# A change to a kernel

A Trainium2 kernel in Tile. Each change is traced through the code before it is run; then its result is given, and at the end why.

## The inputs

From the reference program:

~~~python
D_MODEL = 1024
BATCH = 1
SEQ = 256
DEPTH = 2
GRID_W = 64
CTX_LEN = 256
HEAD_DIM = 64
AXIS_DIM = HEAD_DIM // 2
ROPE_THETA = 10000.0
EPS = 1e-6
Q_BLOCK = 128
N_MOD = 6
GLA_HEADS = 4
GLA_DK = 64
GLA_DV = 128
GLA_GATE_RANK = 16
GLA_GATE_NORM = 16.0
GLA_CHUNK = 64
ATT_HEADS = 8
ATT_KV_HEADS = 2
SWA_HEADS = 16
SWA_KV_HEADS = 2
SWA_WINDOW = 128
MOE_GROUPS = 4
MOE_EXPERTS_PER_GROUP = 4
MOE_TOPK = 2
D_EXPERT = 256
EVEN_WIDTHS = (GLA_HEADS * GLA_DK, GLA_HEADS * GLA_DK, GLA_HEADS * GLA_DV, GLA_HEADS * GLA_DV,
               2 * GLA_GATE_RANK, ATT_HEADS * HEAD_DIM, ATT_KV_HEADS * HEAD_DIM, ATT_KV_HEADS * HEAD_DIM)
EVEN_IN = sum(EVEN_WIDTHS)
EVEN_MIX = GLA_HEADS * GLA_DV + ATT_HEADS * HEAD_DIM
ODD_Q = SWA_HEADS * HEAD_DIM
ODD_KV = SWA_KV_HEADS * HEAD_DIM
ODD_IN = ODD_Q + 2 * ODD_KV
ODD_MIX = ODD_Q
N_EVEN = (DEPTH + 1) // 2
N_ODD = DEPTH // 2
DEPTH_2 = 4
N_MIXERS = 4
RMS_EPS = 1e-6
NEG_INF = -1e30
TINY = 1e-30
A_HEADS = D_MODEL // HEAD_DIM
def setup_inputs(seed=0):
    out = dict(first_inputs(seed))
    for name, value in second_inputs(seed + 1).items():
        if name != "x":
            out[name + "_2"] = value
    return out
def setup_inputs(seed=0):
    import zlib
    import numpy as np
    out = dict(_drawn_inputs(seed))
    spreads = {}
    factors = {'norm_mix': 2.797,
     'gla_gate_b': 2.914,
     'gla_out_norm': 5.802,
     'att_q_norm': 8.0,
     'att_k_norm': 8.0,
     'swa_sink': 8.0,
     'swa_q_norm': 8.0,
     'swa_k_norm': 8.0,
     'router_group_b': 55.698,
     'router_expert_b': 18.489,
     'a_cmp_pos_k_2': 14.43,
     'b_sub_gain_2': 29.808,
     'norm_ffn': 3.551,
     'norm_post_2': 4.157}
    for name, (base, spread) in spreads.items():
        noise = np.random.default_rng([zlib.crc32(name.encode()), seed]).standard_normal(out[name].shape)
        drawn = base * np.exp(spread * noise) if base else spread * noise
        out[name] = jnp.asarray(drawn.astype(out[name].dtype))
    for name, factor in factors.items():
        out[name] = (out[name] * factor).astype(out[name].dtype)
    return out
~~~

## The kernel

This version passes the check below. Parts that the changes do not touch are left out, as marked.

~~~python
# ... lines 1 to 3 stand in the diff
import concourse.bass as bass
import concourse.bacc as bacc
import concourse.tile as tile
from concourse import mybir
F32 = mybir.dt.float32
F32R = mybir.dt.float32r
BF16 = mybir.dt.bfloat16
I32 = mybir.dt.int32
AF = mybir.ActivationFunctionType
ALU = mybir.AluOpType
PSUM = bass.MemoryType.PSUM
DRAM = bass.MemoryType.DRAM
S = 256
D = 1024
KT = 8
EPS = 1e-6
MASKED = -1e35
PATTERNS = ((128, 1), (512, 4), (2048, 16))
def alibi(n):
    return [float(np.float32(2.0 ** (-8.0 * (i + 1) / n))) for i in range(n)]
def constants():
    q = np.arange(128)
    groups = {}
    def group(name, **parts):
        off, at = 0, {}
        for n, a in parts.items():
            at[n] = (off, a.shape[1])
            off += a.shape[1]
        groups["k_" + name] = (np.concatenate([np.asarray(a, np.float32) for a in parts.values()], axis=1), at)
# ... lines 33 to 39 left out
    group("all", ident=np.eye(128), two=(q[:, None] % 32 == np.arange(2)[None, :]) * 1.0)
# ... lines 41 to 61 left out
    group("gla", upto=(q[:, None] <= q[None, :]) / 16.0, **{"from": (q[:, None] >= q[None, :]) / 16.0}, **lvs)
# ... lines 63 to 79 left out
class K:
    def __init__(self, ctx, tc, A, groups):
        self.tc, self.nc, self.A, self.groups = tc, tc.nc, A, groups
# ... lines 83 to 111 left out
    def c(self, name):
        return self.cs[name]
    def psum(self, tag, bufs):
        return self.ps.tile([128, 512], F32, name="ps_" + tag, tag=tag, bufs=bufs)
    def mm(self):
        return self.psum("mm", 2)
    def pss(self):
        return self.psum("s", 3)
    def pst(self):
        return self.psum("t", 2)
    def pso(self):
        return self.psum("o", 1)
    def columns(self, pool, names):
        nc = self.nc
        out = {}
        total = sum(ap.shape[0] for _, ap in names)
# ... lines 128 to 137 left out
        pt = self.pst()
        nc.tensor.transpose(pt[:, :128], rows, self.ident)
        cols = pool.tile([128, 128], F32, name="cols_" + names[0][0])
        nc.vector.tensor_copy(cols, pt[:, :128])
        self.cc_all = cols
        return {k: cols[:, r:r + n] for k, (r, n) in out.items()}
    def wload(self, src, kt=KT):
        n = src.shape[1]
        t = self.wraw.tile([128, 2048], F32, name="w", tag="w")
        v = t[:, :kt * n].rearrange("p (k n) -> p k n", k=kt)
        self.nc.sync.dma_start(v, src.rearrange("(k p) n -> p k n", p=128))
        return v
    def split(self, raw):
# ... lines 151 to 154 left out
        for i in range(0, kt, per):
# ... lines 156 to 158 left out
            nc.scalar.copy(hv, raw[:, i:i + c])
# ... lines 160 to 163 left out
    def wsplit(self, src, kt=KT):
        return self.split(self.wload(src, kt))
# ... lines 166 to 179 left out
    def rstd(self, pool, sq, n):
# ... lines 181 to 185 left out
        part = pool.tile([128, n], F32, name="st_part", tag="st_part")
        nc.vector.tensor_copy(part, p[:, :n])
        p2 = self.pst()
        nc.tensor.matmul(p2[:, :n], self.onesD, part, start=True, stop=True)
# ... lines 190 to 201 left out
    def pre(self, pool, h, gain):
# ... lines 203 to 210 left out
        for k in range(KT):
            nc.vector.scalar_tensor_tensor(u[:, k], h[:, k], gain[:, k:k + 1], r, op0=ALU.mult, op1=ALU.mult)
            nc.scalar.copy(uh[:, k], u[:, k])
# ... lines 214 to 231 left out
    def split_ps(self, hi, lo, p, scale=1.0):
        nc = self.nc
        if scale == 1.0:
            nc.scalar.copy(hi, p)
# ... lines 236 to 244 left out
    def softmax_causal(self, pool, ps, bias, e, mx, sm):
        nc = self.nc
        sb = pool.tile([128, 384], F32, name="sb", tag="sb")
        for t, (o, n) in enumerate(((0, 128), (128, 256))):
            nc.vector.tensor_tensor_reduce(sb[:, o:o + n], ps[:, t, :n], bias[:, o:o + n], scale=-1.0,
                                           scalar=3e38, op0=ALU.add, op1=ALU.min, accum_out=mx[:, t:t + 1])
        for t, (o, n) in enumerate(((0, 128), (128, 256))):
            nc.scalar.activation(e[:, o:o + n], sb[:, o:o + n], AF.Exp, bias=mx[:, t:t + 1], scale=-1.0,
                                 accum_out=sm[:, t:t + 1])
    def turn_causal(self, pool, a):
# ... lines 255 to 260 left out
        nc.scalar.copy(at, p[:, :384])
        return at
    def diff(self, h, gpre, gpost):
        nc, A = self.nc, self.A
# ... lines 265 to 268 left out
        with ExitStack() as ctx:
# ... lines 270 to 283 left out
            nc.scalar.dma_start(sg, A["b_sub_gain_2"][0].unsqueeze(1))
            nc.vector.tensor_scalar_mul(sg, sg, 1.0 - lam0)
            self.constant(pool, "causal")
            u, _ = self.pre(pool, h, gpre)
# ... lines 288 to 295 left out
            for c in range(4):
# ... lines 297 to 308 left out
                for m in range(2):
# ... lines 310 to 315 left out
                    for mp in range(2):
                        r = slice(64 * mp, 64 * mp + 64)
# ... lines 318 to 322 left out
                        self.softmax_causal(wk, pv, bias, e[:, mp], mx[:, 2 * mp:2 * mp + 2], sm[:, 2 * mp:2 * mp + 2])
# ... lines 324 to 336 left out
                    nc.scalar.copy(o[:, hd], po[:, :256])
            oh = pool.tile([128, KT, S], F32R, name="oh")
            ol = pool.tile([128, KT, S], F32R, name="ol")
            for c in range(4):
# ... lines 341 to 356 left out
                nc.scalar.copy(hv, ov)
                nc.vector.tensor_sub(ol[:, 2 * c:2 * c + 2].rearrange("p m n -> p (m n)"), ov, hv.bitcast(F32))
            self.out_proj(pool, h, oh, ol, w_out, gpost)
    def values(self, w_in, col, n, x, v):
        for c in range(n // 256):
            w = self.wsplit(w_in[:, col + 256 * c:col + 256 * c + 256])
# ... lines 363 to 366 left out
    def gate_split(self, wk, w_in, col, x, o, oh, ol):
        nc = self.nc
        for c in range(4):
            w = self.wsplit(w_in[:, col + 256 * c:col + 256 * c + 256])
# ... lines 371 to 379 left out
            nc.scalar.copy(hv, ov)
# ... lines 381 to 388 left out
    def dilated(self, h, gpre, gpost):
        nc, A = self.nc, self.A
# ... lines 391 to 393 left out
        with ExitStack() as ctx:
# ... lines 395 to 397 left out
            u, _ = self.pre(pool, h, gpre)
# ... lines 399 to 406 left out
            for hd in range(H):
# ... lines 408 to 427 left out
                nc.vector.tensor_sub(lse, lse, top[:, None, :].to_broadcast([128, G, 2]))
# ... lines 429 to 431 left out
                nc.vector.tensor_mul(sm, sm, top[:, None, :].to_broadcast([128, G, 2]))
# ... lines 433 to 447 left out
                nc.scalar.copy(o[:, 2 * hd:2 * hd + 2], po.rearrange("p (m n) -> p m n", m=2))
# ... lines 449 to 452 left out
    def stick(self, h, gpre, gpost):
        nc, A = self.nc, self.A
        w_in, w_out = A["d_w_in_2"][0], A["d_w_out_2"][0]
        with ExitStack() as ctx:
# ... lines 457 to 459 left out
            u, _ = self.pre(pool, h, gpre)
# ... lines 461 to 463 left out
            before = self.c("before")[:, None, :].to_broadcast([128, 2, 128])
            minus = self.c("minus")[:, None, :].to_broadcast([128, 2, 128])
# ... lines 466 to 468 left out
            for c in range(4):
# ... lines 470 to 476 left out
                for m in range(2):
                    po = self.pso()
                    for half in range(2):
# ... lines 480 to 484 left out
                        nc.scalar.copy(l, ps[:, :384])
# ... lines 486 to 504 left out
                    nc.scalar.copy(o[:, 2 * c + m], po[:, :256])
# ... lines 506 to 509 left out
    def nsa(self, h, gpre, gpost):
        nc, A = self.nc, self.A
        w_in, w_out = A["a_w_in_2"][0], A["a_w_out_2"][0]
        slopes = alibi(16)
        with ExitStack() as ctx:
# ... lines 515 to 530 left out
            for i, (key, base) in enumerate((("k", 1024), ("v", 1280))):
# ... lines 532 to 537 left out
                for half in range(2):
                    src = pv[64 * half:64 * half + 64]
                    nc.scalar.copy(k2[0:64, half::2, :], src)
                    nc.vector.tensor_copy(k2[64:128, half::2, 0:255], src[:, :, 1:256])
# ... lines 542 to 544 left out
                for g in range(4):
                    view = k2[:, g, :].rearrange("p (n j e) -> p j n e", j=8, e=2)
                    for hf in range(2):
                        nc.gpsimd.tensor_add(x[:, 8 * hf:8 * hf + 8, g, 0:15], view[:, :, hf:hf + 15, 0],
                                             pos[key][:, 8 * hf:8 * hf + 8].unsqueeze(2).to_broadcast([128, 8, 15]))
                X.append(x)
            ph = self.pss()
            for half in range(2):
                wv = [self.wload(A[n][0][1024 * half:1024 * half + 1024, :]) for n in ("a_cmp_w1_k_2", "a_cmp_w1_v_2")]
# ... lines 554 to 566 left out
            pt = self.pst()
            for f in range(2):
                nc.tensor.transpose(pt[:, 128 * f:128 * f + 128], hid[:, 128 * f:128 * f + 128], self.ident)
            hT = wk.tile([128, 2, 128], F32, name="hT", tag="bias")
            nc.vector.tensor_copy(hT, pt[:, :256].rearrange("p (f n) -> p f n", f=2))
# ... lines 572 to 590 left out
            for base, off in ((1536, 16 + S), (2048, 16)):
# ... lines 592 to 596 left out
                for half in range(2):
                    src = pv[64 * half:64 * half + 64]
                    for dst in range(2):
                        dp = slice(64 * dst, 64 * dst + 64)
                        hv, lv = KH[dp, half::2, off:off + S], KL[dp, half::2, off:off + S]
                        nc.scalar.copy(hv, src)
                        nc.vector.tensor_sub(lv, src, hv.bitcast(F32))
            self.values(w_in, 1792, 256, u, vsw[:, 0])
            self.values(w_in, 2304, 256, u, vsw[:, 1])
            wg = self.wload(w_in[:, 2560:2608])
# ... lines 607 to 616 left out
            for g in range(4):
# ... lines 618 to 624 left out
                for hh in range(4):
# ... lines 626 to 642 left out
                    sb = wk.tile([128, 384], F32, name="sbw", tag="sb")
                    for t, (of, pf, n) in enumerate(((0, 16, 128), (128, 160, 256))):
                        nc.vector.tensor_tensor_reduce(sb[:, of:of + n], ps[:, pf:pf + n], bias[:, of:of + n], scale=-1.0,
                                                       scalar=3e38, op0=ALU.add, op1=ALU.min,
                                                       accum_out=mx[:, 1, hh, t:t + 1])
                    for t, (of, n) in enumerate(((0, 128), (128, 256))):
                        nc.scalar.activation(e[:, 1, of:of + n], sb[:, of:of + n], AF.Exp, bias=mx[:, 1, hh, t:t + 1],
# ... lines 650 to 652 left out
                nc.vector.tensor_sub(sc, sc, cm.unsqueeze(3).to_broadcast([128, 2, 4, 16]))
                nc.scalar.activation(sc, sc, AF.Exp)
                nc.vector.tensor_mul(sc, sc, cmpm.unsqueeze(2).to_broadcast([128, 2, 4, 16]))
# ... lines 656 to 659 left out
                nc.vector.tensor_mul(sc, sc, cm.unsqueeze(3).to_broadcast([128, 2, 4, 16]))
# ... lines 661 to 668 left out
                for m in range(2):
# ... lines 670 to 683 left out
                    nc.scalar.copy(o[:, 2 * g + m], po[:, :256])
# ... lines 685 to 688 left out
    def start(self, pool):
        nc, A = self.nc, self.A
        self.x = self.res.tile([128, KT, S], F32, name="xT")
        self.cx = pool.tile([128, KT, S], F32, name="cxT")
        with self.pool("st", 2) as st:
            cc = self.columns(st, [("c", A["c"].rearrange("b (k p) -> (b k) p", p=128)),
                                   ("x", A["c_ctx"].rearrange("(k p) -> k p", p=128))])
            sg = st.tile([128, 16], F32, name="sg")
            both = self.cc_all
            self.sigmoid(sg, both[:, :16])
            self.cond = pool.tile([128, KT, 32], F32, name="cond")
            nc.gpsimd.memset(self.cond, 0.0)
            for i in range(2):
                nc.vector.tensor_mul(self.cond[:, :, i], both[:, 8 * i:8 * i + 8], sg[:, 8 * i:8 * i + 8])
            for src, dst in ((A["x"][0], self.x), (A["ctx"][0], self.cx)):
                for t in range(2):
                    row = st.tile([128, D], F32, name="row", tag="row")
                    nc.scalar.dma_start(row, src[128 * t:128 * t + 128, :])
                    for b in range(2):
                        p = self.pst()
                        for k in range(4):
                            c0 = 128 * (4 * b + k)
# ... lines 711 to 736 stand in the diff
    def modulate(self, pool, src, gs, shift, i, hi=None, lo=None, full=None):
        nc = self.nc
        sq = pool.tile([128, KT, S], F32, name="sq", tag="sq")
        for k in range(KT):
            nc.scalar.square(sq[:, k], src[:, k])
        r = self.rstd(pool, lambda k: sq[:, k], S)
        for k in range(KT):
            nc.vector.scalar_tensor_tensor(sq[:, k], src[:, k], gs[:, k, i:i + 1], r, op0=ALU.mult, op1=ALU.mult)
            b = shift[:, k, i:i + 1]
            if full is not None:
                nc.scalar.activation(full[:, k], sq[:, k], AF.Identity, bias=b)
            else:
                nc.scalar.activation(hi[:, k], sq[:, k], AF.Identity, bias=b)
                nc.vector.scalar_tensor_tensor(lo[:, k], sq[:, k], b, hi[:, k].bitcast(F32), op0=ALU.add, op1=ALU.subtract)
    def twice(self, pool, src, name):
        t = pool.tile([128, 1], F32, name=name)
        for hf in range(2):
            self.nc.scalar.dma_start(t[64 * hf:64 * hf + 64, :], src.unsqueeze(1))
        return t
    def norm_rope(self, wk, ps, n, gain, lat, tag):
        nc = self.nc
        sq = wk.tile([128, n], F32, name="nsq", tag="nsq", bufs=1)
# ... lines 759 to 767 left out
            nc.vector.stream_shuffle(sw, v, [(i + 16) % 32 for i in range(32)])
            nc.gpsimd.tensor_mul(sw, sw, self.c("sin"))
            nc.vector.tensor_mul(v, v, self.c("cos"))
            nc.vector.tensor_add(v, v, sw)
        return qn
    def dup_split(self, kn, KH, KL):
        nc = self.nc
        for g in range(2):
            src = slice(64 * g, 64 * g + 64)
            for dst in range(2):
                nc.scalar.copy(KH[64 * dst:64 * dst + 64, g], kn[src])
            for dst in range(2):
                nc.vector.tensor_sub(KL[64 * dst:64 * dst + 64, g], kn[src], KH[src, g].bitcast(F32))
    def turn(self, wk, a, kts):
        nc = self.nc
        at = wk.tile([128, kts, S], F32, name="atk", tag="atk")
        for b in range(kts // 2):
            p = self.pst()
            for j in range(2):
                kt = 2 * b + j
                for t in range(2):
                    o = 256 * j + 128 * t
                    nc.tensor.transpose(p[:, o:o + 128], a(t)[:, 128 * kt:128 * kt + 128], self.ident)
# ... lines 791 to 804 stand in the diff
                hl = hp.tile([128, KT, 512], F32R, name="hl")
                u = (hh, hl)
                with self.pool("em", 1) as tp:
                    for i, src in ((1, self.cx), (0, self.x)):
                        sl = slice(256 * i, 256 * i + 256)
# ... lines 810 to 817 stand in the diff
                ol = op.tile([128, KT, 512], F32R, name="ol")
                for k in (4, 5, 6, 7, 0, 1, 2, 3):
                    nc.scalar.copy(oh[:, k], o[:, k])
                    nc.vector.tensor_sub(ol[:, k], o[:, k], oh[:, k].bitcast(F32))
                for c in range(4):
                    w = self.wsplit(w_out[:, 256 * c:256 * c + 256])
                    for m in range(2):
                        k = 2 * c + m
                        p = self.mm()
                        self.gemm_cm(p, w, m, (oh, ol))
                        for i, dst in ((0, self.x), (1, self.cx)):
                            nc.vector.scalar_tensor_tensor(dst[:, k], p[:, 256 * i:256 * i + 256], gate[:, k, i:i + 1],
                                                           dst[:, k], op0=ALU.mult, op1=ALU.add)
    def even_attention(self, w_in, u, o):
        nc, A = self.nc, self.A
        with ExitStack() as ctx:
            pool = ctx.enter_context(self.pool("ea", 1))
            wk = ctx.enter_context(self.pool("ew", 2))
            self.constant(pool, "rope")
            gq = self.twice(pool, A["att_q_norm"][0], "gq")
            gk = self.twice(pool, A["att_k_norm"][0], "gk")
            KH = pool.tile([128, 2, 512], F32R, name="KH")
            KL = pool.tile([128, 2, 512], F32R, name="KL")
# ... lines 841 to 851 left out
            for c in range(2):
                w = self.wsplit(w_in[:, 1568 + 256 * c:1568 + 256 * c + 256])
                for m in range(2):
# ... lines 855 to 862 left out
                    for st, key0, kts in ((0, 0, 4), (1, 256, 2)):
                        po = self.pso()
                        for half in range(2):
                            r = slice(64 * half, 64 * half + 64)
                            n = 128 * kts
                            e = wk.tile([128, 2, n], F32, name="e", tag="e")
                            mx = wk.tile([128, 2], F32, name="mx", tag="mx")
                            sm = wk.tile([128, 2], F32, name="sm", tag="sm")
                            for t in range(2):
                                ts = slice(256 * st + 128 * t, 256 * st + 128 * t + 128)
                                ps = self.pss()
                                self.scores(ps[:, :n], qh[r, ts], ql[r, ts], KH[r, g, key0:], KL[r, g, key0:])
                                nc.vector.tensor_reduce(mx[:, t:t + 1], ps[:, :n], axis=mybir.AxisListType.X, op=ALU.max,
                                                        negate=True)
                                nc.scalar.activation(e[:, t], ps[:, :n], AF.Exp, bias=mx[:, t:t + 1],
                                                     accum_out=sm[:, t:t + 1])
                            nc.vector.reciprocal(sm, sm)
                            for t in range(2):
                                nc.vector.tensor_scalar(e[:, t], e[:, t], sm[:, t:t + 1], None, op0=ALU.mult)
                            at = self.turn(wk, lambda t: e[:, t], kts)
                            for kt in range(kts):
                                nc.tensor.matmul(po[r, :256], v[:, key0 // 128 + kt, 64 * g:64 * g + 64], at[:, kt],
# ... lines 885 to 890 stand in the diff
        self.constant(pool, "gla")
        with self.pool("gi", 2) as wk:
            for dst, base, sc in ((QD, 0, 0.125), (KD, 256, 1.0)):
                w = self.wsplit(w_in[:, base:base + 256])
# ... lines 895 to 900 stand in the diff
                        nc.vector.tensor_scalar_mul(dst[64:128, 2 * m + half], src, sc)
            gw = wk.tile([33, 512], F32, name="gw", bufs=1)
            nc.vector.memset(gw, 0.0)
            for z in range(2):
                nc.scalar.dma_start(gw[16 * z:16 * z + 16, 256 * z:256 * z + 256], A["gla_gate_w"][0, z])
            nc.scalar.dma_start(gw[32:33, :], A["gla_gate_b"].rearrange("l z c -> l (z c)"))
            lr = wk.tile([33, 512], F32, name="lr", bufs=1)
            nc.vector.memset(lr[32:33, :], 1.0)
            w = self.wsplit(w_in[:, 1536:1568])
            p = self.mm()
            self.gemm(p[:32, :], lambda k: w[0][k], lambda k: w[1][k], lambda k: u[0][:, k], lambda k: u[1][:, k])
            nc.vector.tensor_copy(lr[:32, :], p[:32, :])
            self.B = pool.tile([128, H, 512], F32, name="B")
            for t in range(4):
                p = self.pss()
                nc.tensor.matmul(p, lr[:, 128 * t:128 * t + 128], gw, start=True, stop=True)
                z = wk.tile([128, 512], F32, name="gz", tag="gz")
                nc.scalar.copy(z, p)
                G = wk.tile([128, 512], F32, name="G", tag="G")
                nc.vector.scalar_tensor_tensor(G, z, -1.0, z, op0=ALU.mult, op1=ALU.min)
                nc.scalar.activation(G, G, AF.Exp)
                nc.scalar.activation(G, G, AF.Ln, bias=1.0)
                nc.vector.scalar_tensor_tensor(G, z, 0.0, G, op0=ALU.min, op1=ALU.subtract)
                p = self.pss()
                for hd in range(H):
                    for z in range(2):
                        c0 = 256 * z + 64 * hd
# ... lines 928 to 933 stand in the diff
                for b in range(2):
                    p = self.mm()
                    for t in range(2):
                        self.gemm_tm(p[:, 256 * t:256 * t + 256], w, 2 * b + t, u)
                    nc.vector.tensor_copy(self.gv[:, 2 * b:2 * b + 2, 256 * c:256 * c + 256],
                                          p.rearrange("p (t n) -> p t n", t=2))
            self.sr = pool.tile([128, H, 512], F32, name="sr")
            for c in range(2):
                w = self.wsplit(w_in[:, 1024 + 256 * c:1280 + 256 * c])
                for m in range(2):
                    p = self.mm()
                    self.gemm_cm(p, w, m, u)
                    sr = self.sr[:, 2 * c + m]
                    self.sigmoid(sr, p)
                    nc.vector.tensor_mul(sr, sr, p)
    def gla(self, QD, KD, o):
        nc, A = self.nc, self.A
        B, v = self.B, self.gv
        with ExitStack() as ctx:
            pool = ctx.enter_context(self.pool("g1", 1))
            wk = ctx.enter_context(self.pool("g2", 2))
            gain = pool.tile([128, 1], F32, name="glan")
            nc.scalar.dma_start(gain, A["gla_out_norm"][0].unsqueeze(1))
# ... lines 957 to 959 left out
            for hp in range(2):
                hs = slice(2 * hp, 2 * hp + 2)
                state = None
                for st in (1, 0):
                    state = self.gla_pair(wk, zeroed, B[:, hs], QD[:, hs], KD[:, hs], v, hp, st, state, o)
# ... lines 965 to 973 left out
    def gla_pair(self, wk, zeroed, B, QD, KD, v, hp, st, state, o):
        nc = self.nc
        sl = slice(256 * st, 256 * st + 256)
        Bs, Qs, Ks = B[:, :, sl], QD[:, :, sl], KD[:, :, sl]
# ... lines 978 to 983 left out
        for z in range(2):
# ... lines 985 to 987 left out
            nc.vector.tensor_sub(E2[r].rearrange("p h (t n) -> p h t n", t=2),
                                 edge[r].unsqueeze(3).to_broadcast([64, 2, 2, 128]), b4)
# ... lines 990 to 992 left out
        for z in range(2):
# ... lines 994 to 998 left out
            nc.scalar.copy(AT[:, z, :, 128 * (1 - z):128 * (1 - z) + 128], p[:, :256].rearrange("p (h n) -> p h n", h=2))
        if st == 1:
            for z in range(2):
                r = slice(64 * z, 64 * z + 64)
                part = E2[r, :, 128 * z:128 * z + 128]
                nc.vector.tensor_mul(part, part, edge[r, :, 1 - z:2 - z].to_broadcast([64, 2, 128]))
# ... lines 1005 to 1010 left out
            nc.scalar.copy(kt, p.rearrange("p (t h n) -> p t h n", t=2, h=2))
# ... lines 1012 to 1016 left out
            left = wk.tile([128, 2, 128], F32, name="left", tag="left")
            nc.vector.tensor_copy(left, p[:, :256].rearrange("p (h n) -> p h n", h=2))
        else:
            left = None
            for z in range(2):
                r = slice(64 * z, 64 * z + 64)
                part = E1[r, :, 128 * (1 - z):128 * (1 - z) + 128]
                nc.vector.tensor_mul(part, part, edge[r, :, z:z + 1].to_broadcast([64, 2, 128]))
        for li, lv in enumerate((64, 32, 16, 8, 4, 2, 1, 0)):
            if lv:
                nb = S // (2 * lv)
                w2 = 2 * lv
                d = wk.tile([128, 2, S], F32, name="d", tag="d")
                blocks = Bs.rearrange("p h (b n) -> p h b n", n=w2)
                nc.vector.tensor_sub(d.rearrange("p h (b n) -> p h b n", n=w2), blocks,
                                     blocks[:, :, :, lv - 1:lv].to_broadcast([128, 2, nb, w2]))
                nc.scalar.activation(d, d, AF.Abs)
                nc.scalar.activation(d, d, AF.Exp, scale=-1.0)
                xq = zeroed[li]
                xk = wk.tile([128, 2, S], F32, name="xk", tag="xk")
                for z in range(2):
                    r = slice(64 * z, 64 * z + 64)
                    ns = slice(lv, w2) if z == 0 else slice(0, lv)
# ... lines 1040 to 1045 stand in the diff
                for hd in range(2):
                    a, b = (xk[:, hd, ts], xq[:, hd, ts]) if lv else (Ks[:, hd, ts], Qs[:, hd, ts])
                    nc.tensor.matmul(p[:, 256 * t + 128 * hd:256 * t + 128 * hd + 128], a, b, start=True, stop=True)
            for t in range(2):
                dst = AT[:, t, :, 128 * t:128 * t + 128]
                pv = p[:, 256 * t:256 * t + 256].rearrange("p (h n) -> p h n", h=2)
                if li == 0:
                    nc.scalar.copy(dst, pv)
                else:
                    mk = self.c(f"lv{lv}" if lv else "ident").bitcast(I32)
                    nc.vector.copy_predicated(dst, mk[:, None, :].to_broadcast([128, 2, 128]), pv)
        for hd in range(2):
            po = self.pso()
            vs = slice(256 * hp + 128 * hd, 256 * hp + 128 * hd + 128)
            for t in range(2):
                nc.tensor.matmul(po[:, :256], v[:, 2 * st + t, vs], AT[:, t, hd], start=t == 0, stop=t == 1 and st == 1)
            if st == 0:
                nc.tensor.matmul(po[:, :256], state[:, hd], E1[:, hd], start=False, stop=True)
            nc.scalar.copy(o[:, 2 * hp + hd, sl], po[:, :256])
        return left
    def odd(self, gs, shift, gate):
        nc, A = self.nc, self.A
        w_in, w_out = A["od_w_in"][0], A["od_w_out"][0]
        with ExitStack() as ctx:
# ... lines 1070 to 1077 left out
            nc.scalar.dma_start(sink, A["swa_sink"].to_broadcast([128, 16]))
# ... lines 1079 to 1085 left out
            with ExitStack() as c1:
# ... lines 1087 to 1090 left out
                with self.pool("om", 1) as tp:
                    for i, src in ((1, self.cx), (0, self.x)):
                        sl = slice(256 * i, 256 * i + 256)
                        self.modulate(tp, src, gs, shift, i, hi=hh[:, :, sl], lo=hl[:, :, sl])
# ... lines 1095 to 1104 left out
                for c in range(4):
                    g = c // 2
                    w = self.wsplit(w_in[:, 256 * c:256 * c + 256])
                    for m in range(2):
# ... lines 1109 to 1116 left out
                        for half in range(2):
                            hd = 2 * b + half
                            r = slice(64 * half, 64 * half + 64)
                            e = wk.tile([128, 2, 512], F32, name="e", tag="e")
                            mx = wk.tile([128, 2], F32, name="mx", tag="mx")
                            sm = wk.tile([128, 2], F32, name="sm", tag="sm")
                            for t in range(2):
                                ts = slice(128 * t, 128 * t + 128)
                                ps = self.pss()
                                self.scores(ps, qh[r, ts], ql[r, ts], KH[r, g], KL[r, g])
                                nc.vector.tensor_tensor_reduce(e[:, t], ps, win[:, t], scale=-1.0,
                                                               scalar=nsink[:, hd:hd + 1], op0=ALU.add, op1=ALU.min,
                                                               accum_out=mx[:, t:t + 1])
                                nc.scalar.activation(e[:, t], e[:, t], AF.Exp, bias=mx[:, t:t + 1], scale=-1.0,
                                                     accum_out=sm[:, t:t + 1])
                            es = wk.tile([128, 2], F32, name="es", tag="es")
                            nc.scalar.activation(es, mx, AF.Exp, bias=sink[:, hd:hd + 1])
                            nc.vector.tensor_add(sm, sm, es)
                            nc.vector.reciprocal(sm, sm)
                            for t in range(2):
                                nc.vector.tensor_scalar(e[:, t], e[:, t], sm[:, t:t + 1], None, op0=ALU.mult)
                            at = self.turn(wk, lambda t: e[:, t], 4)
                            for kt in range(4):
                                nc.tensor.matmul(po[r, :256], v[:, kt, 64 * g:64 * g + 64], at[:, kt],
                                                 start=kt == 0, stop=kt == 3)
                        self.split_ps(oh[:, b], ol[:, b], po[:, :256])
            for c in range(4):
                w = self.wsplit(w_out[:, 256 * c:256 * c + 256])
                p = self.mm()
                for m in range(2):
                    k = 2 * c + m
                    pm = p[:, 256 * m:256 * m + 256]
                    self.gemm_cm(pm, w, m, (oh, ol))
                    nc.vector.scalar_tensor_tensor(self.x[:, k], pm, gate[:, k, 0:1], self.x[:, k], op0=ALU.mult, op1=ALU.add)
    def first_of(self, out, a, top, desc):
        nc = self.nc
        shape = list(a.shape)
        nc.vector.tensor_tensor(out, a, top.unsqueeze(2).to_broadcast(shape), op=ALU.is_equal)
        nc.vector.tensor_mul(out, out, desc[:, None, :].to_broadcast(shape))
        nc.vector.tensor_reduce(top, out, axis=mybir.AxisListType.X, op=ALU.max)
        nc.vector.tensor_tensor(out, out, top.unsqueeze(2).to_broadcast(shape), op=ALU.is_equal)
    def moe_setup(self, pool, layer, T, dp):
        nc, A = self.nc, self.A
        r = {}
        r["w"] = pool.tile([128, KT, 20], F32, name=f"rw{layer}")
        nc.scalar.dma_start(r["w"][:, :, 0:4], A["router_group_w"][layer].rearrange("(k p) n -> p k n", p=128))
        nc.scalar.dma_start(r["w"][:, :, 4:20], A["router_expert_w"][layer].rearrange("(k p) n -> p k n", p=128))
        r["b"] = pool.tile([128, 20], F32, name=f"rb{layer}")
        nc.scalar.dma_start(r["b"][:, 0:4], A["router_group_b"][layer:layer + 1, :].to_broadcast([128, 4]))
        nc.scalar.dma_start(r["b"][:, 4:20], A["router_expert_b"][layer:layer + 1, :].to_broadcast([128, 16]))
        N = 128 * T
# ... lines 1168 to 1171 left out
    def moe(self, layer, r, srcs, gs, shift, gate, C):
        nc, A = self.nc, self.A
# ... lines 1174 to 1176 left out
        with ExitStack() as ctx:
# ... lines 1178 to 1191 left out
            with ExitStack() as c1:
# ... lines 1193 to 1195 left out
                nc.vector.tensor_copy(val[:, :, :, 0:3], self.c("token").rearrange("p (t c) -> p t c", t=4)[:, :T, None, :]
                                      .to_broadcast([128, T, 16, 3]))
                h = hp.tile([128, KT, N], F32, name="h")
                for n, (src, i) in enumerate(srcs):
                    self.modulate(hp, src, gs, shift, i, full=h[:, :, 256 * n:256 * n + 256])
# ... lines 1201 to 1206 left out
                nc.vector.tensor_add(lg, pl[:, :20 * T].rearrange("p (t n) -> p t n", t=T),
                                     r["b"][:, None, :].to_broadcast([128, T, 20]))
# ... lines 1209 to 1212 left out
                nc.vector.tensor_sub(ge, gl, top.unsqueeze(2).to_broadcast([128, T, 4]))
# ... lines 1214 to 1218 left out
                nc.vector.tensor_add(es.rearrange("p t (g e) -> p t g e", g=4), e4, og.unsqueeze(3).to_broadcast([128, T, 4, 4]))
# ... lines 1220 to 1242 left out
                for t in range(T):
                    hot = sm.tile([128, 16, C], BF16, name=f"hot{t}")
                    nc.vector.tensor_tensor(hot, pos[:, t].unsqueeze(2).to_broadcast([128, 16, C]),
                                      self.c("iota")[:, None, :C].to_broadcast([128, 16, C]), op=ALU.is_equal)
# ... lines 1247 to 1273 left out
                for t in range(T):
                    row = wk.tile([128, D], F32, name="row", tag="row")
                    for b in range(2):
# ... lines 1277 to 1279 left out
                        nc.scalar.copy(row[:, 512 * b:512 * b + 512], p)
# ... lines 1281 to 1284 left out
            for e in range(17):
                nxt = None
                if e < 16:
# ... lines 1288 to 1290 left out
                    ws = [self.wload(wgt[j][e], kt=(8, 8, 2)[j]) for j in range(3)]
# ... lines 1292 to 1300 left out
            for n, (src, i) in enumerate(srcs):
                for tt in range(2):
# ... lines 1303 to 1310 left out
                    for b in range(2):
# ... lines 1312 to 1317 left out
                        for k in range(4):
                            kk = 4 * b + k
                            dst = src[:, kk, 128 * tt:128 * tt + 128]
                            nc.vector.scalar_tensor_tensor(dst, p[:, 128 * k:128 * k + 128], gate[:, kk, i:i + 1], dst,
                                                           op0=ALU.mult, op1=ALU.add)
    def up128(self, wk, xg, ws):
        nc = self.nc
        xt = wk.tile([128, KT, 128], F32, name="xt", tag="xt")
        for b in range(2):
# ... lines 1327 to 1330 left out
            eng = nc.scalar.copy if b else nc.vector.tensor_copy
# ... lines 1332 to 1340 left out
        pt = self.pso()
        for f in range(2):
            nc.tensor.transpose(pt[:, 128 * f:128 * f + 128], hid[:, 128 * f:128 * f + 128], self.ident)
        ht = wk.tile([128, 2, 128], F32, name="ht", tag="ht")
        nc.vector.tensor_copy(ht, pt[:, :256].rearrange("p (f n) -> p f n", f=2))
        return ht
    def down128(self, wk, ht, w):
        nc = self.nc
        y = wk.tile([128, D], F32, name="y", tag="y")
        for j in range(2):
# ... lines 1351 to 1354 left out
            eng = nc.scalar.copy if j else nc.vector.tensor_copy
            eng(y[:, cs], p)
        return y
    def up64(self, wk, xg, ws):
# ... lines 1359 to 1363 left out
        nc.scalar.copy(xt, p.rearrange("p (k n) -> p k n", k=KT))
# ... lines 1365 to 1374 left out
        pt = self.pso()
        for f in range(2):
            nc.tensor.transpose(pt[:, 64 * f:64 * f + 64], hid[:, 128 * f:128 * f + 128], self.ident[:64, :64])
        ht = wk.tile([128, 2, 64], F32, name="ht", tag="ht")
        nc.vector.tensor_copy(ht, pt[:, :128].rearrange("p (f n) -> p f n", f=2))
        return ht
    def down64(self, wk, ht, w):
# ... lines 1382 to 1387 left out
        nc.scalar.copy(y[:, :512], p[:64])
        nc.vector.tensor_copy(y[:, 512:], p[64:])
        return y
    def moe_rest(self, r, T, C, wgt, rk, m, o2):
# ... lines 1392 to 1396 left out
        with ExitStack() as ctx:
# ... lines 1398 to 1402 left out
            nc.vector.scalar_tensor_tensor(slot, rk, 16.0, self.c("up")[:, None, :].to_broadcast([128, T, 16]),
# ... lines 1404 to 1468 left out
    def finish(self, out):
        nc = self.nc
        with self.pool("fin", 2) as pool:
            for t in range(2):
                row = pool.tile([128, D], F32, name="orow", tag="orow")
                for b in range(2):
                    p = self.pst()
                    for k in range(4):
                        nc.tensor.transpose(p[:, 128 * k:128 * k + 128], self.x[:, 4 * b + k, 128 * t:128 * t + 128], self.ident)
                    eng = nc.scalar.copy if b else nc.vector.tensor_copy
                    eng(row[:, 512 * b:512 * b + 512], p)
                    nc.sync.dma_start(out[128 * t:128 * t + 128, 512 * b:512 * b + 512], row[:, 512 * b:512 * b + 512])
    def program(self, out):
        A = self.A
        C0, C1 = 128, 64
        with ExitStack() as ctx:
            pool = ctx.enter_context(self.pool("blk1", 1))
            dp = ctx.enter_context(self.tc.tile_pool(name="dr", bufs=1, space=DRAM))
            mp = ctx.enter_context(self.pool("mp", 2))
            self.start(pool)
            per = lambda n: A[n].rearrange("l (k p) -> (l k) p", p=128)
            g = self.columns(self.const, [("mix", per("norm_mix")), ("ffn", per("norm_ffn")),
                                          ("pre", per("norm_pre_2")), ("post", per("norm_post_2"))])
            mb = self.columns(pool, [("mb", per("mod_b"))])["mb"]
# ... lines 1493 to 1511 stand in the diff
        for i, mixer in enumerate((self.nsa, self.diff, self.dilated, self.stick)):
            mixer(self.x, g["pre"][:, 8 * i:8 * i + 8], g["post"][:, 8 * i:8 * i + 8])
        self.finish(out)
_INPUTS = ("x", "c", "ctx", "c_ctx", "mod_w", "mod_b", "norm_mix", "norm_ffn", "ev_w_in", "ev_w_out", "gla_gate_w",
           "gla_gate_b", "gla_out_norm", "att_q_norm", "att_k_norm", "od_w_in", "od_w_out", "swa_sink", "swa_q_norm",
           "swa_k_norm", "router_group_w", "router_group_b", "router_expert_w", "router_expert_b", "exp_w_gate",
           "exp_w_up", "exp_w_down", "norm_pre_2", "norm_post_2", "a_w_in_2", "a_w_out_2", "a_cmp_pos_k_2",
           "a_cmp_pos_v_2", "a_cmp_w1_k_2", "a_cmp_w2_k_2", "a_cmp_w1_v_2", "a_cmp_w2_v_2", "b_w_in_2", "b_w_out_2",
           "b_lambda_2", "b_sub_gain_2", "c_w_in_2", "c_w_out_2", "d_w_in_2", "d_w_out_2")
def kernel(**inputs):
    from concourse.bass_utils import run_bass_kernel_spmd
    groups = constants()
    arrays = {n: np.ascontiguousarray(np.asarray(inputs[n])) for n in _INPUTS}
    arrays.update({n: np.ascontiguousarray(a) for n, (a, _) in groups.items()})
    nc = bacc.Bacc("TRN2", target_bir_lowering=False, num_devices=1)
    A = {n: nc.dram_tensor(n, a.shape, mybir.dt.from_np(a.dtype), kind="ExternalInput").ap() for n, a in arrays.items()}
    out = nc.dram_tensor("out_0_dram", (1, S, D), F32, kind="ExternalOutput").ap()
    with tile.TileContext(nc) as tc:
        with ExitStack() as ctx:
            K(ctx, tc, A, groups).program(out[0])
    if not nc.is_finalized():
        nc.finalize()
    r = run_bass_kernel_spmd(nc, [arrays], core_ids=[0])
    return r.results[0]["out_0_dram"]
~~~

## The check

Each version is built for the chip and then run in the instruction-level simulator with its race detector on. The run must end, and the outputs must be finite and agree with the reference within bounds. A version can fail by a data race, a semaphore race, a deadlock, NaN or inf, wrong values, a read of memory that it has not written, or a refusal by the build. The simulator fills memory that was never written with NaN and refuses most reads of bytes that still belong to an earlier tile. Tile gives a tile its slot at its first write; tiles of one tag take their slots in the order in which the code first writes them, while other ready work may be reordered; a deadlock over slots is found when the kernel is built.

## Change 1, to the kernel above

~~~diff
--- before.py
+++ after.py
@@ -1,3 +1,4 @@
+import itertools
 import math
 from contextlib import ExitStack
 import numpy as np
@@ -711,26 +712,28 @@
                             nc.tensor.transpose(p[:, 128 * k:128 * k + 128], row[:, c0:c0 + 128], self.ident)
                         nc.vector.tensor_copy(dst[:, 4 * b:4 * b + 4, 128 * t:128 * t + 128],
                                               p.rearrange("p (k n) -> p k n", k=4))
-    def mod(self, pool, i, mod, mb, part):
-        nc = self.nc
-        src = self.A["mod_w"][i]
-        pt = self.psum("o", 1)
-        for hf in range(2):
+    def mod_steps(self, pool, i, mod, mb, part, after=None):
+        nc = self.nc
+        for c in range(4):
+            col = 1024 * part + 256 * c
+            w = self.wload(self.A["mod_w"][i][:, col:col + 256])
             p = self.mm()
-            for c in range(2):
-                col = 1024 * part + 512 * hf + 256 * c
-                w = self.wload(src[:, col:col + 256])
-                for k in range(KT):
-                    j = 32 * (k % 4)
-                    nc.tensor.matmul(p[j:j + 32, 256 * c:256 * c + 256], self.cond[:, k], w[:, k],
-                                     start=k < 4, stop=k >= 4)
-            sb = pool.tile([128, 512], F32, name="modp", tag="modp")
-            nc.scalar.copy(sb, p)
-            for m in range(4):
-                k = 4 * hf + m
-                nc.tensor.matmul(pt[:, 2 * k:2 * k + 2], sb[:, 128 * m:128 * m + 128], self.c("two"), start=True, stop=True)
-        nc.vector.tensor_add(mod[:, part], pt[:, :16].rearrange("p (k i) -> p k i", i=2),
-                             mb[:, 8 * part:8 * part + 8].unsqueeze(2).to_broadcast([128, KT, 2]))
+            for k in range(KT):
+                j = 32 * (k % 4)
+                nc.tensor.matmul(p[j:j + 32, :256], self.cond[:, k], w[:, k], start=k < 4, stop=k >= 4)
+            sb = pool.tile([128, 256], F32, name="modp", tag="modp")
+            nc.scalar.copy(sb, p[:, :256])
+            for m in range(2):
+                nc.tensor.matmul(p[:, 256 + 2 * m:258 + 2 * m], sb[:, 128 * m:128 * m + 128], self.c("two"), start=True, stop=True)
+            k = 8 * part + 2 * c
+            nc.vector.tensor_add(mod[:, part, 2 * c:2 * c + 2], p[:, 256:260].rearrange("p (k i) -> p k i", i=2),
+                                 mb[:, k:k + 2].unsqueeze(2).to_broadcast([128, 2, 2]))
+            if c == 3 and after:
+                after()
+            yield
+    def tick(self, n=1):
+        for _ in range(n):
+            next(self.beside, None)
     def mod_gain(self, out, mod, scale, gain):
         self.nc.vector.scalar_tensor_tensor(out, mod[:, scale], 1.0, gain.unsqueeze(2).to_broadcast([128, KT, 2]),
                                             op0=ALU.add, op1=ALU.mult)
@@ -791,14 +794,12 @@
             eng = nc.scalar.copy if b == 0 else nc.vector.tensor_copy
             eng(at[:, 2 * b:2 * b + 2], p.rearrange("p (k n) -> p k n", k=2))
         return at
-    def even(self, gs, shift, gate, fill):
+    def even(self, gs, shift, gate):
         nc, A = self.nc, self.A
         w_in, w_out = A["ev_w_in"][0], A["ev_w_out"][0]
         with ExitStack() as ctx:
             oo = ctx.enter_context(self.pool("e0", 1))
             o = oo.tile([128, KT, 512], F32, name="o")
-            QD = oo.tile([128, 4, 512], F32, name="QD")
-            KD = oo.tile([128, 4, 512], F32, name="KD")
             with ExitStack() as c1:
                 hp = c1.enter_context(self.pool("eh", 1, "right"))
                 hh = hp.tile([128, KT, 512], F32R, name="hh")
@@ -810,8 +811,9 @@
                         self.modulate(tp, src, gs, shift, i, hi=hh[:, :, sl], lo=hl[:, :, sl])
                 self.even_attention(w_in, u, o)
                 e1 = ctx.enter_context(self.pool("e1", 1))
+                QD = e1.tile([128, 4, 512], F32, name="QD")
+                KD = e1.tile([128, 4, 512], F32, name="KD")
                 self.gla_in(e1, w_in, u, QD, KD)
-            fill()
             self.gla(QD, KD, o)
             with self.pool("eo", 1) as op:
                 oh = op.tile([128, KT, 512], F32R, name="oh")
@@ -885,6 +887,7 @@
                                                  start=kt == 0, stop=kt == kts - 1)
                         sl = slice(256 * st, 256 * st + 256)
                         nc.scalar.copy(o[:, 4 + b, sl], po[:, :256])
+                        self.tick()
     def gla_in(self, pool, w_in, u, QD, KD):
         nc, A = self.nc, self.A
         H = 4
@@ -895,6 +898,7 @@
                 for m in range(2):
                     p = self.mm()
                     self.gemm_cm(p, w, m, u)
+                    self.tick()
                     for half in range(2):
                         src = p[64 * half:64 * half + 64]
                         nc.scalar.mul(dst[0:64, 2 * m + half], src, sc)
@@ -928,6 +932,7 @@
                         nc.tensor.matmul(p[64 * z:64 * z + 64, 128 * hd:128 * hd + 128], G[:, c0:c0 + 64],
                                          self.c(("upto", "from")[z]), start=True, stop=True)
                 nc.vector.tensor_copy(self.B[:, :, 128 * t:128 * t + 128], p.rearrange("p (h n) -> p h n", h=H))
+                self.tick()
             self.gv = pool.tile([128, 4, 512], F32, name="gv")
             for c in range(2):
                 w = self.wsplit(w_in[:, 512 + 256 * c:768 + 256 * c])
@@ -1040,6 +1045,8 @@
                     cut = lambda a: a[r].rearrange("p h (b n) -> p h b n", n=w2)[:, :, :, ns]
                     nc.vector.tensor_mul(cut(xq), cut(d), cut(Qs))
                 nc.gpsimd.tensor_mul(xk, d, Ks)
+            if li % 2 == 0:
+                self.tick()
             p = self.pss()
             for t in range(2):
                 ts = slice(128 * t, 128 * t + 128)
@@ -1493,19 +1500,15 @@
             mods = [pool.tile([128, 6, KT, 2], F32, name=f"mod{i}") for i in range(2)]
             gsm = [pool.tile([128, KT, 2], F32, name=f"gsm{i}") for i in range(2)]
             gsf = [pool.tile([128, KT, 2], F32, name=f"gsf{i}") for i in range(2)]
-            def mod(i, parts):
+            def steps(i, parts):
+                after = {1: lambda: self.mod_gain(gsm[i], mods[i], 1, g["mix"][:, 8 * i:8 * i + 8]),
+                         4: lambda: self.mod_gain(gsf[i], mods[i], 4, g["ffn"][:, 8 * i:8 * i + 8])}
                 for p in parts:
-                    self.mod(mp, i, mods[i], mb[:, 48 * i:48 * i + 48], p)
-                    if p == 1:
-                        self.mod_gain(gsm[i], mods[i], 1, g["mix"][:, 8 * i:8 * i + 8])
-                    if p == 4:
-                        self.mod_gain(gsf[i], mods[i], 4, g["ffn"][:, 8 * i:8 * i + 8])
-            mod(0, (0, 1))
+                    yield from self.mod_steps(mp, i, mods[i], mb[:, 48 * i:48 * i + 48], p, after.get(p))
+            self.beside = itertools.chain(steps(0, (1, 0, 2, 4, 3, 5)), steps(1, (1, 0, 2, 4, 3, 5)))
+            self.tick(8)
             moe = [self.moe_setup(pool, 0, 4, dp), self.moe_setup(pool, 1, 2, dp)]
-            def fill():
-                mod(0, (2, 3, 4, 5))
-                mod(1, range(6))
-            self.even(gsm[0], mods[0][:, 0], mods[0][:, 2], fill)
+            self.even(gsm[0], mods[0][:, 0], mods[0][:, 2])
             self.moe(0, moe[0], [(self.x, 0), (self.cx, 1)], gsf[0], mods[0][:, 3], mods[0][:, 5], C0)
             self.odd(gsm[1], mods[1][:, 0], mods[1][:, 2])
             self.moe(1, moe[1], [(self.x, 0)], gsf[1], mods[1][:, 3], mods[1][:, 5], C1)
~~~

### Trace

1. The hunks, in order.
 - Imports: `import itertools` is added.
 - `mod` becomes the generator `mod_steps`. Each trip takes one 256-column `wload`, one `mm` bank, a `modp` tile of [128,256], and writes `mod[:, part, 2c:2c+2]`. `tick` advances `self.beside`.
 - `even` loses `fill`. `QD` and `KD` leave pool `e0` for `e1`, and `fill()` goes.
 - `even_attention` gains a tick after `nc.scalar.copy(o[:, 4 + b, sl], po[:, :256])`.
 - `gla_in` gains a tick after `self.gemm_cm(p, w, m, u)`, and one after the copy into `self.B`.
 - `gla_pair` gains a tick for even `li`.
 - `program` builds a chain of two `steps` generators and calls `self.tick(8)`.

2. PSUM layout of one `mod_steps` trip, with c = 0. The question is whether the small matmuls spoil the sum in the same bank. For k = 0..3 the outputs go to rows 0, 32, 64 and 96 of columns 0:256 with `start=k < 4`; k = 4..7 return to those rows without start. The Trainium skill's PSUM page says that a starting matmul clears bits over the whole bank in the quadrants that it writes, so each quadrant is cleared once by its own first matmul, and k = 4..7 add. `nc.scalar.copy(sb, p[:, :256])` follows, and the two matmuls onto columns 256:258 and 258:260 need `sb`, so the first sum has already been read. The second of them, with `start=True`, clears bits but not data, and nothing accumulates later in that bank. The values survive.

3. Arithmetic of the trip. `self.c("two")` is 1 where q % 32 equals i, so the matmul sums the four row groups and picks i = 0, 1. For m, columns 256+2m hold channel block 2c+m. `rearrange("p (k i) -> p k i", i=2)` gives [128,2,2], matching `mod[:, part, 2c:2c+2]` and `mb[:, k:k+2]` with k = 8·part + 2c. For part 5, c = 3 this is 46:48 of the 48 columns passed. Shapes agree. The add runs on VectorE with a single PSUM input and an SBUF second input, which is legal.

4. Slots of tag `mm`, two of them. In `gla_in` the tick sits between `self.gemm_cm(p, w, m, u)` and the reads of `src`. There `p` holds one slot and the trip's bank takes the other; the trip's own readers are issued inside the trip, so its slot is released without needing anything later than `p`'s readers. The next `self.mm()` can take the slot of the outer `p`, whose readers come directly after the tick. No cycle arises. At the other ticks no outer `mm` tile is held on the printed lines.

5. Weight slots. `mod_steps` calls `wload` once and consumes `w` in the same trip. The pool's count stands in lines left out, but `moe` takes `[self.wload(wgt[j][e], ...) for j in range(3)]` alive together, so one more during a held weight fits even if `split` kept the raw tile. That closes it.

6. Moved `QD` and `KD`. They are created in `e1` before `self.gla_in(e1, w_in, u, QD, KD)` writes them; `gla` reads them while `e1` is still open on `ctx`. At the peak inside `gla_in` the same tiles coexist as before; during attention 16 KiB per partition is freed. `modp` halves. Space does not grow.

7. Who supplies each modulation column, and when. Each part takes four trips, so the chain has 2 × 6 × 4 = 48 trips. `self.tick(8)` runs trips 1-8: layer 0, parts 1 and 0. `gsm[0]` is formed at trip 4 by `after()`, ahead of its reader in `even`. The late-binding question for the lambdas closes because `i` is a parameter of `steps`.

8. Count of the ticks in `even`.
 - Attention: c has 2 trips, m has 2, and the `st` loop has 2; the tick stands at the indentation of the `st` body, giving 8. Running total 16.
 - `gla_in`, first loop: 2 destinations × 2 m = 4. Total 20.
 - `gla_in`, gate loop: t in range(4), giving 4. Total 24. Layer 0 is complete here.
 - `gla_pair`: `li` runs 0..7 and ticks at 0, 2, 4, 6, giving 4 per call. Calls are hp 0, 1 × st 1, 0 = 4, giving 16. Total 40.

 The hunk headers' line offsets (+1, +3, +1, +2, +3, +4, +5, +7) account for every added line, so no tick sits elsewhere. `tick` is new, so lines left out and unchanged cannot call it.

9. What trips 25-40 cover. Layer 1's order is (1, 0, 2, 4, 3, 5): trips 25-28 part 1, 29-32 part 0, 33-36 part 2, 37-40 part 4. Trips 41-48, parts 3 and 5, remain in the generator. Does anything drain it afterwards? After `self.even(...)` come `self.moe(0, ...)`, `self.odd(...)` and `self.moe(1, ...)`, with no tick or `next`. Nothing does.

10. Earlier readers on this state. The output gate `mods[0][:, 2]` was finished at trip 12, `gsf[0]` and parts 3 and 5 of layer 0 by trip 24, and `odd`'s `gsm[1]`, `mods[1][:, 0]` and `mods[1][:, 2]` by trip 36. All are written before their reads.

11. The last reader: `self.moe(1, moe[1], [(self.x, 0)], gsf[1], mods[1][:, 3], mods[1][:, 5], C1)`. `gsf[1]` exists, from trip 40. Inside, `self.modulate(hp, src, gs, shift, i, full=...)` takes `b = shift[:, k, i:i + 1]` and passes it as `bias=b` to the activation; those bytes are `mods[1][:, 3, k, 0]`. Only `mod_steps` writes `mods`, and part 3 of layer 1 was never traced. The removed block `mod(1, range(6))` had written it. The tile itself has a slot through its other parts, so the read reaches bytes nobody filled. Later `gate[:, kk, i:i + 1]` reads part 5 likewise.

12. Weighing. PSUM, slots, shapes and the moved tiles hold. The shortfall of 8 trips is fixed by the loop counts and is met on every schedule, at the second MoE's modulation. The unwritten bytes hold the simulator's NaN fill, so a NaN in the output would be the consequence, but the cause and first event is the read of never-written memory. The forecast is a failure of that kind.

Verdict before the run: it reads memory that it has not written, or goes out of bounds (chance of passing: 3 in 100).

### Result

The version read memory that it had not written, or went out of bounds.

~~~text
RuntimeError: Attempt to read data for sbuf tensor mod1_187 (id: 27) accessed memory that's uninitialized
~~~

## Trying a fix

Steps 8, 9 and 11 already found this fault. The message's `mod1_187` is the tile `mods[1]`, named `mod1`; 40 of the 48 trips run, so its parts 3 and 5 stay unwritten when `self.moe(1, ...)` reads them. The number 27 is only the tensor's id.

~~~diff
--- before.py
+++ after.py
@@ -1510,4 +1510,6 @@
             moe = [self.moe_setup(pool, 0, 4, dp), self.moe_setup(pool, 1, 2, dp)]
             self.even(gsm[0], mods[0][:, 0], mods[0][:, 2])
+            for _ in self.beside:
+                pass
             self.moe(0, moe[0], [(self.x, 0), (self.cx, 1)], gsf[0], mods[0][:, 3], mods[0][:, 5], C0)
             self.odd(gsm[1], mods[1][:, 0], mods[1][:, 2])
~~~

The loop exhausts the chain after `even`, so trips 41 to 48 write parts 3 and 5 of layer 1 before either MoE is traced, whatever the tick counts. The interleaved ticks stay. Pool `mp` is still open, no outer `mm` tile is held, and no new tile shape appears, so space does not grow. The run had already built and reached a late reader; what remains is a fault that the early stop hid, such as a wrong value or a race. Chance of passing: 93 in 100.

The patched version passed the check.

The run confirms that draining the chain after `even` removes the refused read and leaves no failure behind it; the patched version was not run on a chip. It cures the fault, because parts 3 and 5 are now computed. The ticks inside `even` stay; trips 41 to 48 are traced in one block instead of beside other work. The loop could also stand between `self.odd(...)` and the second `self.moe(...)`, a place that no run tested.

## Why change 1 failed

The deciding rule comes from the check: a version can fail by a read of memory that it has not written. A generator's body writes nothing until it is advanced, so creating the chain supplies no column by itself. Before the change, `mod(1, range(6))` inside `fill` protected these reads by tracing every part of layer 1.

A chip would be harmed too (not run): by the code, shift and gate would be whatever SBUF held.

The trace in hindsight. The forecast was right, and for the real cause. Steps 8 and 9 decided it, and step 11 found the reader. A recount of the loops agrees, including the header offsets in step 8 and the 16 KiB in step 6. Step 5 rested partly on inference, since the weight pool's count and part of `split` are left out. Step 4 likewise spoke only for printed lines at the attention tick. The patched version keeps the same `mod_steps` body, the same ticks and the moved `QD` and `KD`, so its pass supports steps 2 to 6 in the simulator.

To carry over. When straight-line work becomes a generator advanced by scattered ticks, multiply out the trips and the ticks before each reader; `next(gen, None)` stays silent whether the work is finished or left over.
